# A change to a kernel

A Trainium2 kernel in Tile for eight cores. Each change is traced through the code before it is run; then its result is given, and at the end why.

## The inputs

From the reference program:

~~~python
D_MODEL = 1024
BATCH = 1
SEQ = 128
DEPTH = 2
DEC_BATCH = 1
DEC_SEQ = 1024
PAST_LEN = 128
GRID_W = 64
N_MIXERS = 2
EXPAND = 2
D_INNER = EXPAND * D_MODEL
N_HEADS = 8
HEAD_DIM = D_INNER // (2 * N_HEADS)
V_DIM = 2 * HEAD_DIM
AXIS_DIM = HEAD_DIM // 2
ROPE_BASE = 10000.0
N_FOURIER_GROUPS = 8
FOURIER_GROUP_DIM = D_INNER // N_FOURIER_GROUPS
N_FOURIER_LAYERS = (DEPTH + 1) // 2
N_ATTN_LAYERS = DEPTH // 2
Q_BLOCK = 128
EPS = 1e-6
LAMBDA_STD = 0.1
kernel_name = 'hybrid_fnet_diffattn_dit_step'
_drawn_inputs = setup_float32
def setup_float32(seed: int = 0) -> dict:
    key = jax.random.key(0)
    ks = jax.random.split(key, 19)
    nrm = jax.random.normal
    f32 = jnp.float32
    return {
        'x_prompt': nrm(ks[0], (BATCH, SEQ, D_MODEL), f32),
        'x_sample': nrm(ks[1], (DEC_BATCH, DEC_SEQ, D_MODEL), f32),
        'cache_k': nrm(ks[2], (DEC_BATCH, N_ATTN_LAYERS, PAST_LEN, N_HEADS, 2 * HEAD_DIM), f32),
        'cache_v': nrm(ks[3], (DEC_BATCH, N_ATTN_LAYERS, PAST_LEN, N_HEADS, V_DIM), f32),
        'c': nrm(ks[4], (DEC_BATCH, D_MODEL), f32),
        'c_ctx': nrm(ks[5], (D_MODEL,), f32),
        'norm_g': 1.0 + 0.01 * nrm(ks[6], (DEPTH, D_MODEL), f32),
        'w_ada': 0.5 * D_MODEL ** -0.5 * nrm(ks[7], (DEPTH, D_MODEL, 3 * D_MODEL), f32),
        'b_ada': 0.01 * nrm(ks[8], (DEPTH, 3 * D_MODEL), f32),
        'w_in_fourier': D_MODEL ** -0.5 * nrm(ks[9], (N_FOURIER_LAYERS, D_MODEL, 2 * D_INNER), f32),
        'w_out_fourier': D_INNER ** -0.5 * nrm(ks[10], (N_FOURIER_LAYERS, D_INNER, D_MODEL), f32),
        'w_in_attn': D_MODEL ** -0.5 * nrm(ks[11], (N_ATTN_LAYERS, D_MODEL, 4 * D_INNER), f32),
        'w_out_attn': D_INNER ** -0.5 * nrm(ks[12], (N_ATTN_LAYERS, D_INNER, D_MODEL), f32),
        'lam_q1': LAMBDA_STD * nrm(ks[13], (N_ATTN_LAYERS, HEAD_DIM), f32),
        'lam_k1': LAMBDA_STD * nrm(ks[14], (N_ATTN_LAYERS, HEAD_DIM), f32),
        'lam_q2': LAMBDA_STD * nrm(ks[15], (N_ATTN_LAYERS, HEAD_DIM), f32),
        'lam_k2': LAMBDA_STD * nrm(ks[16], (N_ATTN_LAYERS, HEAD_DIM), f32),
        'subln_g': 1.0 + 0.01 * nrm(ks[17], (N_ATTN_LAYERS, V_DIM), f32),
        'final_norm_g': 1.0 + 0.01 * nrm(ks[18], (D_MODEL,), f32),
    }
def setup_float32(seed=0):
    import zlib
    import numpy as np
    out = dict(_drawn_inputs(seed))
    spreads = {}
    factors = {'cache_k': 7.531,
     'cache_v': 6.55,
     'norm_g': 5.907,
     'b_ada': 4.032,
     'lam_q1': 64.0,
     'lam_k1': 64.0,
     'lam_q2': 7.231,
     'lam_k2': 7.907,
     'subln_g': 63.831,
     'final_norm_g': 32.638}
    for name, (base, spread) in spreads.items():
        noise = np.random.default_rng([zlib.crc32(name.encode()), seed]).standard_normal(out[name].shape)
        drawn = base * np.exp(spread * noise) if base else spread * noise
        out[name] = __import__('jax').numpy.asarray(drawn.astype(out[name].dtype))
    for name, factor in factors.items():
        out[name] = (out[name] * factor).astype(out[name].dtype)
    return out
def setup_inputs():
    return {k: jnp.asarray(v).astype(jnp.bfloat16) for k, v in setup_float32(0).items()}
~~~

## The kernel

This version passes the check below.

~~~python
import math
import numpy as np
import concourse.bass as bass
from concourse import mybir
G = [list(range(8))]
BF = mybir.dt.bfloat16
F16 = mybir.dt.float16
F32 = mybir.dt.float32
AF = mybir.ActivationFunctionType
OP = mybir.AluOpType
AX = mybir.AxisListType
EPS = 1e-6
LAM_INIT = 0.8 - 0.6 * math.exp(-0.3)
def input_shard_spec():
    eight = ("core_a", "core_b", "hbm")
    return {
        "w_ada": (None, None, eight),
        "cache_k": (None, None, None, eight, None),
        "cache_v": (None, None, None, eight, None),
    }
def _tables():
    c = np.arange(256)
    def cs(f, a, b, n):
        return f(2 * np.pi * ((a[:, None] * b[None, :]) % n) / n)
    kc = np.arange(129)
    cc = cs(np.cos, c, kc, 256)
    ss = cs(np.sin, c, kc, 256)
    tp = np.concatenate([cc, ss], 1) / 1024.0
    tm = np.concatenate([cc, -ss], 1) / 1024.0
    t = np.stack([tp, tm], 0).reshape(2, 2, 128, 258).transpose(2, 0, 1, 3)
    m = np.arange(512)
    n = np.arange(512)
    cn = cs(np.cos, m, n, 1024).reshape(4, 128, 512).transpose(1, 0, 2)
    sn = cs(np.sin, m, n, 1024).reshape(4, 128, 512).transpose(1, 0, 2)
    seq = np.stack([cn, sn], 1)
    mp = np.arange(128)
    sc = math.sqrt(1024.0 / 128.0)
    seqp = np.stack([cs(np.cos, mp, mp, 128) * sc, cs(np.sin, mp, mp, 128) * sc], 1)
    alt = ((-1.0) ** np.arange(514))[None, :]
    rows = np.repeat(np.arange(16), 64)
    cols = np.tile(np.arange(64), 16)
    inv = 10000.0 ** (-np.arange(0, 64, 2) / 64.0)
    ar, ac = rows[:, None] * inv, cols[:, None] * inv
    ang = np.concatenate([ar, ar, ac, ac], -1).T
    rope = np.stack([np.cos(ang), np.sin(ang)], 1)
    rot = np.zeros((128, 128))
    for a in (0, 64):
        for j in range(32):
            rot[a + 32 + j, a + j] = -1.0
            rot[a + j, a + 32 + j] = 1.0
    eye = np.eye(128)
    f16 = lambda x: np.ascontiguousarray(x).astype(np.float16)
    return dict(
        t=f16(t.reshape(128, -1)),
        seq=f16(seq.reshape(128, -1)),
        seqp=f16(seqp.reshape(128, -1)),
        alt=f16(alt),
        altc=f16(np.repeat(((-1.0) ** np.arange(128))[:, None], 2, 1)),
        rope=f16(rope.reshape(128, -1)),
        re=f16(np.concatenate([rot, eye], 1)),
        eye32=np.eye(128, dtype=np.float32),
    )
def kernel(tc, ins, outs):
    nc = tc.nc
    V, S, PE, PL, SP = nc.vector, nc.scalar, nc.tensor, nc.gpsimd, nc.sync
    T = {k: nc.inline_tensor(v, name="tab_" + k) for k, v in _tables().items()}
    from contextlib import ExitStack
    with ExitStack() as es:
        pool = es.enter_context(tc.sbuf_pool(name="main", bufs=1))
        p0g = tc.sbuf_pool(name="p0", bufs=1)
        p0 = p0g.__enter__()
        cst = p0.tile([128, 2, 8], BF, name="cst")
        S.dma_start(out=cst[:, 0, :], in_=ins["c_ctx"].rearrange("(p k) -> p k", k=8))
        S.dma_start(out=cst[:, 1, :], in_=ins["c"][0].rearrange("(p k) -> p k", k=8))
        re = pool.tile([128, 256], F16, name="re")
        S.dma_start(out=re[:], in_=T["re"][:, :])
        wada = [p0.tile([128, 8, 384], BF, name=f"wada{l}") for l in range(2)]
        SP.dma_start(out=wada[0][:], in_=ins["w_ada"][0].rearrange("(p k) c -> p k c", k=8))
        xs_ = ins["x_sample"][0].rearrange("(n t) c -> t n c", t=128)
        xt = p0.tile([128, 9, 1024], BF, name="xt")
        for a in (0, 2):
            SP.dma_start(out=xt[:, a : a + 2, :], in_=xs_[:, a : a + 2, :])
        rows = p0.tile([74, 128], BF, name="rows")
        S.dma_start(out=rows[0:16, :], in_=ins["norm_g"].rearrange("l (k p) -> (l k) p", p=128))
        S.dma_start(out=rows[16:64, :], in_=ins["b_ada"].rearrange("l (k p) -> (l k) p", p=128))
        S.dma_start(out=rows[64:72, :], in_=ins["final_norm_g"].rearrange("(k p) -> k p", p=128))
        S.dma_start(out=rows[72:74, :], in_=ins["subln_g"][0].rearrange("(k p) -> k p", p=128))
        pid = SP.partition_id()
        wf = p0.tile([128, 8, 512], BF, name="wf")
        wfi = ins["w_in_fourier"][0].rearrange("(k p) c -> p k c", p=128)
        SP.dma_start(out=wf[:, :, 0:256], in_=wfi[:, :, bass.ds(pid * 256, 256)])
        warm = pool.tile([128, 1], F32, name="warm")
        V.memset(warm[:], 0.0)
        S.activation(warm[:], warm[:], AF.Exp)
        rot, eye = re[:, 0:128], re[:, 128:256]
        eyeb = pool.tile([128, 128], BF, name="eyeb")
        V.tensor_copy(eyeb[:], eye)
        ones = pool.tile([128, 128], BF, name="ones")
        V.memset(ones[:], 1.0)
        epsb = pool.tile([128, 1], F32, name="epsb")
        V.memset(epsb[:], EPS)
        mhalf = pool.tile([128, 80], F32, name="mhalf")
        V.memset(mhalf[:], -0.5)
        ps1 = tc.psum_pool(name="ps1", bufs=8)
        psp = ps1.__enter__()
        def bank(dt=F32, shape=(128, 512)):
            return psp.tile(list(shape), dt, name="acc", tag="acc")
        def allgather(dst, src, stream=None, pat="R p f -> S p R f"):
            with tc.collective(replica_groups=G, shared_outs=[dst], sems=1, stream=stream) as cc:
                (r,) = cc.sems
                inc = cc.remote_dma_broadcast_einops(dst, src, remote_sem=r, repeat=pat)
                cc.wait_inc(r, inc, acquire=[dst])
        def alltoall(dst, src, stream=None, pat="R p S f -> S p R f"):
            with tc.collective(replica_groups=G, shared_outs=[dst], sems=1, stream=stream) as cc:
                (r,) = cc.sems
                inc = cc.remote_dma_broadcast_einops(dst, src, remote_sem=r, rearrange=pat)
                cc.wait_inc(r, inc, acquire=[dst])
        cth = p0.tile([128, 2, 8], F32, name="cth")
        S.activation(cth[:], cst[:], AF.Tanh, scale=0.5)
        chi = p0.tile([128, 8, 2], F16, name="chi")
        V.scalar_tensor_tensor(chi[:].rearrange("p k c -> p c k"), cth[:], 1.0, cst[:], op0=OP.add, op1=OP.mult)
        def ada(l):
            a_ps = bank(F32, (128, 6))
            for j in range(3):
                for k in range(8):
                    PE.matmul(
                        a_ps[:, 2 * j : 2 * j + 2], wada[l][:, k, j * 128 : (j + 1) * 128], chi[:, k, :],
                        start=(k == 0), stop=(k == 7),
                    )
            am = pool.tile([128, 6], F32, name=f"am{l}")
            V.tensor_scalar(am[:], a_ps[:], 0.5, None, OP.mult)
            aa = pool.tile([128, 8, 6], F32, name=f"aa{l}")
            allgather(aa[:], am[:])
            return aa
        def params(l, aa):
            m = pool.tile([128, 24, 2], F32, name=f"m{l}")
            V.tensor_tensor(
                m[:], aa[:].rearrange("p r (j c) -> p (r j) c", c=2),
                gT[:, 16 + 24 * l : 40 + 24 * l].unsqueeze(2).to_broadcast([128, 24, 2]), op=OP.add,
            )
            gn = pool.tile([128, 8, 2], F32, name=f"gn{l}")
            V.scalar_tensor_tensor(
                gn[:], m[:, 8:16, :], 1.0, gT[:, 8 * l : 8 * l + 8].unsqueeze(2).to_broadcast([128, 8, 2]),
                op0=OP.add, op1=OP.mult,
            )
            return m[:, 0:8, :], gn, m[:, 16:24, :]
        ss = pool.tile([128, 9], F32, name="ss")
        ms = pool.tile([128, 9], F32, name="ms")
        rvx = pool.tile([128, 9], F32, name="rvx")
        xnA = pool.tile([128, 5, 1024], F16, name="xnA", tag="gA")
        xnB = pool.tile([128, 4, 1024], F16, name="xnB", tag="gB")
        xn = [xnA[:, 0:2], xnA[:, 2:4], xnB[:, 0:2], xnB[:, 2:4], xnA[:, 4:5]]
        def normalize(g):
            t0, t1 = 2 * g, min(2 * g + 2, 9)
            for t in range(t0, t1):
                if t % 2 == 0:
                    sq = p0.tile([128, 1024], BF, name="sqa", tag="sqa", bufs=1)
                    S.activation(sq[:], xt[:, t, :], AF.Square, accum_out=ss[:, t : t + 1])
                else:
                    sq = p0.tile([128, 1024], BF, name="sqv", tag="sqv", bufs=1)
                    V.scalar_tensor_tensor(
                        sq[:], xt[:, t, :], 1.0, xt[:, t, :], op0=OP.mult, op1=OP.mult, accum_out=ss[:, t : t + 1]
                    )
            V.tensor_scalar(ms[:, t0:t1], ss[:, t0:t1], 1.0 / 1024, EPS, OP.mult, OP.add)
            PL.tensor_tensor(rvx[:, t0:t1], ms[:, t0:t1], mhalf[:, 0 : t1 - t0], op=OP.pow)
            for t in range(t0, t1):
                V.tensor_scalar(xn[g][:, t - t0, :], xt[:, t, :], rvx[:, t : t + 1], None, OP.mult)
        hAB = pool.tile([128, 2, 8, 512], F16, name="hAB", tag="hAB")
        hA, hB = hAB[:, 0], hAB[:, 1]
        hP = pool.tile([128, 8, 128], F16, name="hP", tag="hP", bufs=1)
        normalize(0)
        normalize(1)
        aa0 = ada(0)
        def hold(dst, after):
            PL.tensor_copy(dst, after)
        late = aa0[:, 7, 0:2]
        for a in (4, 6):
            hold(xt[:, a, 0:2], late)
            SP.dma_start(out=xt[:, a : a + 2, :], in_=xs_[:, a : a + 2, :])
        hold(wf[:, 0, 256:258], late)
        SP.dma_start(out=wf[:, :, 256:512], in_=wfi[:, :, bass.ds(pid * 256 + 2048, 256)])
        hold(xt[:, 8, 0:2], late)
        SP.dma_start(out=xt[:, 8, :], in_=ins["x_prompt"][0])
        tt = p0.tile([128, 2, 2, 258], F16, name="tt")
        hold(tt[:, 0, 0, 0:2], late)
        SP.dma_start(out=tt[:].rearrange("p a b c -> p (a b c)"), in_=T["t"][:, :])
        seq = p0.tile([128, 2, 4, 512], F16, name="seq")
        hold(seq[:, 0, 0, 0:2], late)
        SP.dma_start(out=seq[:].rearrange("p a b c -> p (a b c)"), in_=T["seq"][:, :])
        seqp = p0.tile([128, 2, 128], F16, name="seqp")
        hold(seqp[:, 0, 0:2], late)
        SP.dma_start(out=seqp[:].rearrange("p a b -> p (a b)"), in_=T["seqp"][:, :])
        alt = p0.tile([1, 514], F16, name="alt")
        hold(alt[:, 0:2], late[0:1])
        SP.dma_start(out=alt[:], in_=T["alt"][:, :])
        altc = p0.tile([128, 2], F16, name="altc")
        hold(altc[:, 0:2], late)
        SP.dma_start(out=altc[:], in_=T["altc"][:, :])
        hold(wada[1][:, 0, 0:2], late)
        SP.dma_start(out=wada[1][:], in_=ins["w_ada"][1].rearrange("(p k) c -> p k c", k=8))
        xa = p0.tile([80, 1024], BF, name="xa")
        xb = p0.tile([64, 1024], BF, name="xb")
        hold(xa[:, 0:2], late[0:80])
        SP.dma_start(out=xa[0:64, :], in_=ins["x_sample"][0][bass.ds(pid * 64, 64), :])
        SP.dma_start(out=xa[64:80, :], in_=ins["x_prompt"][0][bass.ds(pid * 16, 16), :])
        hold(xb[:, 0:2], late[0:64])
        for q in range(4):
            SP.dma_start(out=xb[16 * q : 16 * q + 16, :], in_=ins["x_sample"][0][bass.ds(pid * 16 + 512 + 128 * q, 16), :])
        wof = pool.tile([128, 16, 1024], BF, name="wof", tag="W32")
        for q in range(4):
            hold(wof[:, 4 * q, 0:2], late)
            SP.dma_start(out=wof[:, 4 * q : 4 * q + 4, :], in_=ins["w_out_fourier"][0].rearrange("(k p) c -> p k c", p=128)[:, 4 * q : 4 * q + 4, :])
        wa = pool.tile([128, 8, 4, 256], BF, name="wa", tag="W16")
        wai = ins["w_in_attn"][0].rearrange("(k p) c -> p k c", p=128)
        def load_wa(j, after):
            hold(wa[:, 0, j, 0:2], after)
            SP.dma_start(out=wa[:, :, j], in_=wai[:, :, bass.ds(pid * 256 + 2048 * j, 256)])
        rope = pool.tile([128, 2, 1024], F16, name="rope")
        hold(rope[:, 0, 0:2], late)
        SP.dma_start(out=rope[:].rearrange("p a b -> p (a b)"), in_=T["rope"][:, :])
        ck = pool.tile([128, 256], BF, name="ck")
        hold(ck[:, 0:2], late)
        SP.dma_start(out=ck[:], in_=ins["cache_k"][0, 0, :, 0, :])
        lamv = pool.tile([128, 4, 128], BF, name="lamv")
        hold(lamv[:, 0, 0:2], late)
        for j, nm in enumerate(("lam_q1", "lam_k1", "lam_q2", "lam_k2")):
            SP.dma_start(out=lamv[:, j, :], in_=ins[nm][0].partition_broadcast(128))
        subr = pool.tile([128, 256], BF, name="subr")
        hold(subr[:, 0:2], late)
        SP.dma_start(out=subr[:], in_=ins["subln_g"][0].partition_broadcast(128))
        eye32 = pool.tile([128, 128], F32, name="eye32")
        hold(eye32[:, 0:2], late)
        SP.dma_start(out=eye32[:], in_=T["eye32"][:, :])
        r_ps = bank(BF, (128, 74))
        PE.transpose(r_ps[:], rows[:], eyeb[0:74, 0:74])
        gT = pool.tile([128, 74], F32, name="gT")
        V.tensor_copy(gT[:], r_ps[:])
        par = [params(0, aa0)]
        def mod0(dst, k, src, cond, n):
            sh, gn, _ = par[0]
            if n == 1 or k % 2:
                S.activation(
                    dst[:, k, :], src, AF.Identity, scale=gn[:, k, cond : cond + 1], bias=sh[:, k, cond : cond + 1]
                )
            else:
                V.tensor_scalar(
                    dst[:, k, :], src, gn[:, k, cond : cond + 1], sh[:, k, cond : cond + 1], OP.mult, OP.add
                )
        def modulate0(dst, gs, cond):
            n = sum(2 if g < 4 else 1 for g in gs)
            for k in range(8):
                ps = bank(F16, (128, n, 128))
                for j in range(n):
                    PE.transpose(ps[:, j, :], xn[gs[j // 2]][:, j % 2, k * 128 : (k + 1) * 128], eye)
                mod0(dst, k, ps[:].rearrange("p a b -> p (a b)"), cond, n)
        modulate0(hA, (0, 1), 1)
        uT = p0.tile([128, 2, 512], F16, name="uT")
        uR = p0.tile([128, 2, 514], F16, name="uR")
        uP = p0.tile([128, 2, 128], F16, name="uP")
        gS = p0.tile([128, 2, 1024], F16, name="gS")
        gP = p0.tile([128, 2, 128], F16, name="gP")
        V.memset(uR[:, :, 0:1], 0.0)
        def silu2(dst, src, n, p):
            th = p.tile([128, 512], F16, name="th", tag="th", bufs=2)
            S.activation(th[:, :n], src, AF.Tanh, scale=0.5)
            V.scalar_tensor_tensor(dst, th[:, :n], 1.0, src, op0=OP.add, op1=OP.mult)
        def project0(ci, h):
            ps = bank()
            hh = (hA, hB)[h]
            for k in range(8):
                PE.matmul(ps[:], wf[:, k, ci * 128 : (ci + 1) * 128], hh[:, k, :], start=(k == 0), stop=(k == 7))
            if ci >= 2:
                silu2(gS[:, ci - 2, h * 512 : (h + 1) * 512], ps[:], 512, p0)
            elif h == 0:
                S.copy(uT[:, ci, :], ps[:])
            else:
                V.tensor_copy(uR[:, ci, 1:513], ps[:, ::-1])
        def project0p():
            psP = bank(F32, (128, 4, 128))
            for ci in range(4):
                for k in range(8):
                    PE.matmul(psP[:, ci, :], wf[:, k, ci * 128 : (ci + 1) * 128], hP[:, k, :], start=(k == 0), stop=(k == 7))
            V.tensor_copy(uP[:], psP[:, 0:2, :])
            silu2(gP[:].rearrange("p a b -> p (a b)"), psP[:, 2:4, :].rearrange("p a b -> p (a b)"), 256, p0)
        for ci in range(4):
            project0(ci, 0)
        normalize(2)
        normalize(3)
        modulate0(hB, (2, 3), 1)
        project0(0, 1)
        project0(1, 1)
        normalize(4)
        modulate0(hP, (4,), 0)
        project0p()
        x0T = pool.tile([128, 8, 144], F32, name="x0T")
        NT = (80, 64)
        OFF = (0, 80)
        def transpose_x0(h, src):
            n = NT[h]
            p2 = bank(BF, (128, 8, n))
            for k in range(8):
                PE.transpose(p2[:, k, :], src[:, k * 128 : (k + 1) * 128], eyeb[:n, :n])
            S.copy(x0T[:, :, OFF[h] : OFF[h] + n], p2[:])
        lp = pool.tile([128, 2, 128], F32, name="lp")
        V.tensor_tensor(lp[:, 0], lamv[:, 0], lamv[:, 1], op=OP.mult)
        V.tensor_tensor(lp[:, 1], lamv[:, 2], lamv[:, 3], op=OP.mult)
        ls = pool.tile([128, 2], F32, name="ls")
        V.tensor_reduce(ls[:], lp[:], AX.X, OP.add)
        le = pool.tile([128, 2], F32, name="le")
        S.activation(le[:], ls[:], AF.Exp)
        nlam = pool.tile([128, 1], F32, name="nlam")
        V.tensor_tensor(nlam[:], le[:, 1:2], le[:, 0:1], op=OP.subtract)
        V.tensor_scalar(nlam[:], nlam[:], -LAM_INIT, None, OP.add)
        A = p0.tile([128, 4, 512], F16, name="A")
        def spread(dst, src, parts):
            sv = src.rearrange("p (a b) -> p a b", a=2)
            dv = dst.rearrange("p (a b) -> p a b", a=4)
            V.tensor_copy(dv[:parts, 0:4:2, :], sv[:parts, :, 0:128])
            S.copy(dv[:parts, 1:4:2, :], sv[:parts, :, 128:0:-1])
        def channel_dft():
            for i in range(4):
                ps = bank(F32, (128, 258))
                for ct in range(2):
                    PE.matmul(ps[:], uT[:, ct, 128 * i : 128 * i + 128], tt[:, 0, ct, :], start=(ct == 0), stop=False)
                for ct in range(2):
                    PE.matmul(ps[:], uR[:, ct, 128 * i : 128 * i + 128], tt[:, 1, ct, :], start=False, stop=(ct == 1))
                spread(A[:, i, :], ps[:], 128)
            ps = bank(F32, (1, 258))
            for ct in range(2):
                PE.matmul(ps[:], uR[:, ct, 512:513], tt[:, 0, ct, :], start=(ct == 0), stop=(ct == 1))
            spread(Am[:], ps[:], 1)
            ps = bank(F32, (128, 258))
            for ct in range(2):
                PE.matmul(ps[:], uP[:, ct, :], tt[:, 0, ct, :], start=(ct == 0), stop=(ct == 1))
            spread(AP_[:], ps[:], 128)
        Am = p0.tile([1, 512], F16, name="Am")
        AP_ = p0.tile([128, 512], F16, name="AP_")
        channel_dft()
        P1, P2, Q1, Q2 = bank(), bank(), bank(), bank()
        for b_, (ps, c0, cs_) in enumerate(((Q1, 256, 1), (P1, 0, 0), (Q2, 384, 1), (P2, 128, 0))):
            for i in range(4):
                PE.matmul(ps[:], A[:, i, c0 : c0 + 128], seq[:, cs_, i, :], start=(i == 0), stop=(cs_ == 1 and i == 3))
            if cs_ == 0:
                PE.matmul(ps[:], Am[:, c0 : c0 + 128], alt[:, 0:512], start=False, stop=True)
        pm = bank(F32, (128, 2))
        for j in range(2):
            for i in range(4):
                PE.matmul(pm[:, j : j + 1], A[:, i, 128 * j : 128 * j + 128], altc[:, 0:1], start=(i == 0), stop=False)
            PE.matmul(pm[:, j : j + 1], Am[:, 128 * j : 128 * j + 128], alt[:, 0:1], start=False, stop=True)
        fP, fQ = bank(F32, (128, 2, 128)), bank(F32, (128, 2, 128))
        for j in range(2):
            PE.matmul(fP[:, j, :], AP_[:, 128 * j : 128 * j + 128], seqp[:, 0, :], start=True, stop=True)
            PE.matmul(fQ[:, j, :], AP_[:, 256 + 128 * j : 384 + 128 * j], seqp[:, 1, :], start=True, stop=True)
        project0(2, 1)
        project0(3, 1)
        transpose_x0(0, xa)
        transpose_x0(1, xb)
        oA = p0.tile([128, 8, 2, 80], F16, name="oA")
        oB = p0.tile([128, 8, 2, 64], F16, name="oB")
        qs = p0.tile([128, 2, 512], F16, name="qs")
        qP = p0.tile([128, 2, 128], F16, name="qP")
        S.copy(qP[:], fQ[:])
        dP = p0.tile([128, 2, 128], F16, name="dP")
        V.tensor_tensor(dP[:, 0], fP[:, 0], qP[:, 0], op=OP.subtract)
        V.tensor_tensor(dP[:, 1], fP[:, 1], qP[:, 1], op=OP.add)
        for j in range(2):
            V.tensor_tensor(
                oA[:, :, j, 64:80], dP[:, j].rearrange("p (r t) -> p r t", r=8),
                gP[:, j].rearrange("p (r t) -> p r t", r=8), op=OP.mult,
            )
        S.copy(qs[:, 0], Q1[:])
        S.copy(qs[:, 1], Q2[:])
        d = p0.tile([128, 2, 512], F16, name="d")
        e = p0.tile([128, 2, 512], F16, name="e")
        for j, ps in enumerate((P1, P2)):
            V.tensor_tensor(d[:, j], ps[:], qs[:, j], op=(OP.subtract, OP.add)[j])
            V.tensor_tensor(
                oA[:, :, j, 0:64], d[:, j].rearrange("p (r t) -> p r t", r=8),
                gS[:, j, 0:512].rearrange("p (r t) -> p r t", r=8), op=OP.mult,
            )
        rA = p0.tile([128, 8, 160], F16, name="rA")
        alltoall(rA[:], oA[:].rearrange("p s j t -> p s (j t)"), "x")
        for j in (1, 0, 2):
            load_wa(j, rA[:, 7, 0:2])
        for j, ps in enumerate((P1, P2)):
            V.tensor_copy(e[:, j, 0:1], pm[:, j : j + 1])
            V.tensor_tensor(e[:, j, 1:512], ps[:, 511:0:-1], qs[:, j, 511:0:-1], op=(OP.add, OP.subtract)[j])
            V.tensor_tensor(
                oB[:, :, j, :].rearrange("p r (q t) -> p q r t", q=4), e[:, j].rearrange("p (q r t) -> p q r t", q=4, r=8),
                gS[:, j, 512:1024].rearrange("p (q r t) -> p q r t", q=4, r=8), op=OP.mult,
            )
        rB = p0.tile([128, 8, 128], F16, name="rB")
        alltoall(rB[:], oB[:].rearrange("p s j t -> p s (j t)"), "y")
        load_wa(3, rB[:, 7, 0:2])
        par.append(params(1, ada(1)))
        x1T = pool.tile([128, 8, 144], F32, name="x1T")
        h1m = [pool.tile([128, 8, 80], F16, name="h1A"), pool.tile([128, 8, 64], F16, name="h1B")]
        h1g = [pool.tile([128, 8, 640], F16, name="hgA", tag="gA"), pool.tile([128, 8, 512], F16, name="hgB", tag="gB")]
        ones32 = pool.tile([80, 128], F32, name="ones32")
        V.memset(ones32[:], 1.0)
        SEG = {0: (0, 80, ((0, 64, 1), (64, 80, 0))), 1: (80, 64, ((0, 64, 1),)), 2: (80, 48, ((0, 48, 1),)), 3: (128, 16, ((0, 16, 1),))}
        def outproj(ch, ct, w, src, gate, xin, xout, sq, getbank):
            off, n, parts = SEG[ch]
            r = src[:].rearrange("p r (j t) -> p (r j) t", j=2)
            ps = getbank(F32, (128, n))
            for k in range(16):
                PE.matmul(ps[:], w[:, k, ct * 128 : (ct + 1) * 128], r[:, k, :], start=(k == 0), stop=(k == 15))
            for a, b, cond in parts:
                V.scalar_tensor_tensor(
                    xout[:, ct, off + a : off + b], ps[:, a:b], gate[:, ct, cond : cond + 1],
                    xin[:, ct, off + a : off + b], op0=OP.mult, op1=OP.add,
                )
            S.activation(sq[:, ct, 0:n], xout[:, ct, off : off + n], AF.Square)
        def rstd(ch, sq, getbank, p):
            n = SEG[ch][1]
            st = getbank(F32, (80, 1))
            for k in range(8):
                PE.matmul(st[:n], sq[:, k, 0:n], ones[:, 0:1], start=(k == 0), stop=(k == 7))
            ms = p.tile([80, 1], F32, name="oms1", tag="oms1", bufs=2)
            S.activation(ms[:n], st[:n], AF.Sqrt, bias=epsb[:n], scale=1.0 / 1024)
            rv = p.tile([80, 1], F32, name="orv1", tag="orv1", bufs=2)
            V.reciprocal(rv[:n], ms[:n])
            return rv
        wsq = pool.tile([128, 1], F32, name="wsq")
        V.tensor_scalar(wsq[:], gS[:, 1, 1023:1024], 0.0, 1.0, OP.mult, OP.add)
        S.activation(wsq[:], wsq[:], AF.Sqrt)
        gt1 = par[1][2]
        for h, src in enumerate((rA, rB)):
            n = NT[h]
            sqx = pool.tile([128, 8, 80], BF, name="sqx", tag="sqx", bufs=2)
            for ct in range(8):
                outproj(h, ct, wof, src, par[0][2], x0T, x1T, sqx, bank)
            rv = rstd(h, sqx, bank, pool)
            dv = pool.tile([80, 80], F32, name="dv", tag="dv", bufs=2)
            V.tensor_scalar(dv[:n, :n], eye[:n, :n], rv[:n], None, OP.mult)
            bc = bank(F32, (128, n))
            PE.matmul(bc[:], ones32[:n, :], dv[:n, :n], start=True, stop=True)
            for q in range(2):
                V.tensor_tensor(
                    h1m[h][:, 4 * q : 4 * q + 4], x1T[:, 4 * q : 4 * q + 4, OFF[h] : OFF[h] + n],
                    bc[:].unsqueeze(1).to_broadcast([128, 4, n]), op=OP.mult,
                )
            allgather(h1g[h][:], h1m[h][:].rearrange("p k t -> p (k t)"), "xy"[h])
            if h == 1:
                S.activation(wsq[:], wsq[:], AF.Exp)
        p0g.__exit__(None, None, None)
        p1 = es.enter_context(tc.sbuf_pool(name="p1", bufs=1, reuse_waits="tile"))
        getbank = [bank]
        def bank2(dt=F32, shape=(128, 512)):
            return getbank[0](dt, shape)
        vt = p1.tile([128, 9, 256], BF, name="vt")
        SP.dma_start(out=vt[:, 8, :], in_=ins["cache_v"][0, 0, :, 0, :])
        woa = pool.tile([128, 16, 1024], BF, name="woa", tag="W32")
        hAB = pool.tile([128, 2, 8, 512], F16, name="hAB1", tag="hAB")
        hA, hB = hAB[:, 0], hAB[:, 1]
        hP = pool.tile([128, 8, 128], F16, name="hP", tag="hP", bufs=1)
        def modulate1(dst, src, cond, split=False):
            sh, gn, _ = par[1]
            for k in range(8):
                o = dst[:, k, :].rearrange("p (r t) -> p r t", r=8)
                i = src[:, :, k, :]
                if split:
                    o = dst[:, k, :].rearrange("p (q r t) -> p r q t", q=4, r=8)
                    i = i.rearrange("p r (q t) -> p r q t", q=4)
                if k % 3 == 1:
                    S.activation(
                        o, i, AF.Identity, scale=gn[:, k, cond : cond + 1], bias=sh[:, k, cond : cond + 1]
                    )
                else:
                    V.tensor_scalar(
                        o, i, gn[:, k, cond : cond + 1], sh[:, k, cond : cond + 1], OP.mult, OP.add
                    )
        hgA = h1g[0][:].rearrange("p r (k t) -> p r k t", k=8)
        hgB = h1g[1][:].rearrange("p r (k t) -> p r k t", k=8)
        modulate1(hA, hgA[:, :, :, 0:64], 1)
        kT = p1.tile([128, 2, 1152], F16, name="kT")
        qT = p1.tile([128, 2, 1024], F16, name="qT")
        kP = p1.tile([128, 2, 128], F16, name="kP")
        qPr = p1.tile([128, 2, 128], F16, name="qPr")
        vP = p1.tile([128, 256], BF, name="vP")
        sg = p1.tile([128, 9, 256], BF, name="sg")
        kvo = p1.tile([128, 512], BF, name="kvo")
        SC = 128.0 ** -0.5
        subs = p1.tile([128, 256], F32, name="subs")
        PL.tensor_scalar(subs[:], subr[:], 0.5 * (1.0 - LAM_INIT), None, OP.mult)
        ckh = p1.tile([128, 256], F16, name="ckh")
        V.tensor_copy(ckh[:], ck[:])
        ckp = bank2(F16, (128, 2, 128))
        for c in range(2):
            PE.transpose(ckp[:, c, :], ckh[:, c * 128 : (c + 1) * 128], eye)
        V.tensor_copy(kT[:, :, 1024:1152], ckp[:])
        pending = []
        def flush():
            while pending:
                pending.pop(0)()
        def project_qk(h, which, c):
            src = (hA, hB)[h]
            dst = (qT, kT)[which]
            ps = bank2()
            for k in range(8):
                PE.matmul(ps[:], wa[:, k, which, c * 128 : (c + 1) * 128], src[:, k, :], start=(k == 0), stop=(k == 7))
            raw = p1.tile([128, 512], F16, name="raw", tag="raw", bufs=3)
            S.activation(raw[:], ps[:], AF.Copy, scale=(SC if which == 0 else 1.0))
            sl = slice(h * 512, h * 512 + 512)
            xc = p1.tile([128, 512], F16, name="xc", tag="xc", bufs=3)
            xs = p1.tile([128, 512], F16, name="xs", tag="xs", bufs=3)
            V.tensor_tensor(xs[:], raw[:], rope[:, 1, sl], op=OP.mult)
            V.tensor_tensor(xc[:], raw[:], rope[:, 0, sl], op=OP.mult)
            flush()
            def finish():
                p2 = bank2()
                PE.matmul(p2[:], rot, xs[:], start=True, stop=True)
                V.tensor_tensor(dst[:, c, sl], p2[:], xc[:], op=OP.add)
            pending.append(finish)
        def project_vg(i, lhs):
            ps = bank2()
            for k in range(8):
                PE.matmul(ps[:], lhs(k), wa[:, k, 2:4, :].rearrange("p a b -> p (a b)"), start=(k == 0), stop=(k == 7))
            th = p1.tile([128, 256], F16, name="tg", tag="tg", bufs=2)
            S.activation(th[:], ps[:, 256:512], AF.Tanh, scale=0.5)
            if i == 8:
                V.tensor_copy(vP[:], ps[:, 0:256])
                V.tensor_copy(kvo[:, 256:512], ps[:, 0:256])
            else:
                V.tensor_copy(vt[:, i, :], ps[:, 0:256])
            s2 = p1.tile([128, 256], F16, name="s2", tag="s2", bufs=2)
            V.scalar_tensor_tensor(s2[:], th[:], 1.0, ps[:, 256:512], op0=OP.add, op1=OP.mult)
            PL.tensor_tensor(sg[:, i, :], s2[:], subs[:], op=OP.mult)
            flush()
        aoA = p1.tile([128, 8, 2, 80], BF, name="aoA")
        aoB = [p1.tile([128, 8, 2, 48], BF, name="aoB1"), p1.tile([128, 8, 2, 16], BF, name="aoB2")]
        st_ = {}
        def region(i, c):
            if i == 8:
                return st_["ps8"][:, c, :]
            return sbig[c][:, 0:1152]
        def scores(i, c):
            if not 0 <= i <= 8:
                return
            if i == 8:
                if c == 0:
                    st_["ps8"] = bank2(F32, (128, 2, 128))
                PE.matmul(region(i, c), qPr[:, c, :], kP[:, c, :], start=True, stop=True)
            else:
                jobs = ((0, 512, 0), (512, 512, 512), (1024, 128, 1024))
                for a, n, ka in jobs:
                    PE.matmul(
                        region(i, c)[:, a : a + n], qT[:, c, i * 128 : (i + 1) * 128], kT[:, c, ka : ka + n],
                        start=True, stop=True,
                    )
            nm = p1.tile([128, 1], F32, name="nm", tag="nm", bufs=4)
            V.tensor_reduce(nm[:], region(i, c), AX.X, OP.max, negate=True)
            st_[("nm", i, c)] = nm
        def expo(i, c):
            if not 0 <= i <= 8:
                return
            w = 128 if i == 8 else 1152
            p = p1.tile([128, 1152], BF, name="p", tag="p", bufs=4)
            z = p1.tile([128, 1], F32, name="z", tag="z", bufs=6)
            S.activation(p[:, 0:w], region(i, c), AF.Exp, bias=st_.pop(("nm", i, c))[:], accum_out=z[:])
            st_[("p", i, c)] = (p, z)
        def diag(i, c):
            if not 0 <= i <= 8:
                return
            p, z = st_[("p", i, c)]
            r = p1.tile([128, 1], F32, name="r", tag="r", bufs=6)
            V.reciprocal(r[:], z[:])
            dg = p1.tile([128, 128], BF, name="dg", tag="dg", bufs=5)
            PL.tensor_scalar(dg[:], eyeb[:], r[:], 1.0 if c == 0 else nlam[:], OP.mult, OP.mult)
            st_[("d", i, c)] = (p, dg)
        def combine(i, part):
            if not 0 <= i <= 8:
                return
            nt = 1 if i == 8 else 9
            (p0_, d0), (p1_, d1) = st_[("d", i, 0)], st_[("d", i, 1)]
            if part == 0:
                st_[("a", i)] = p1.tile([128, 9, 128], BF, name="aT", tag="aT", bufs=2)
            aT = st_[("a", i)]
            a, b = 4 * part, min(4 * part + 4, nt)
            ps = bank2(F32, (128, 4, 128))
            for t in range(a, b):
                PE.matmul(ps[:, t - a, :], p0_[:, t * 128 : (t + 1) * 128], d0[:], start=True, stop=False)
                PE.matmul(ps[:, t - a, :], p1_[:, t * 128 : (t + 1) * 128], d1[:], start=False, stop=True)
            S.copy(aT[:, a:b, :], ps[:, 0 : b - a, :])
        def value(i):
            if not 0 <= i <= 8:
                return
            nt = 1 if i == 8 else 9
            aT = st_.pop(("a", i))
            o = bank2(F32, (128, 256))[:]
            for t in range(nt):
                PE.matmul(o, aT[:, t, :], vP[:] if i == 8 else vt[:, t, :], start=(t == 0), stop=(t == nt - 1))
            st_[("o", i)] = o
        def head_out(i):
            if not 0 <= i <= 8:
                return
            o = st_.pop(("o", i))
            sq = p1.tile([128, 256], BF, name="osq", tag="osq", bufs=2)
            ss = p1.tile([128, 1], F32, name="oss", tag="oss", bufs=4)
            S.activation(sq[:], o, AF.Square, accum_out=ss[:])
            og = p1.tile([128, 256], BF, name="og", tag="og", bufs=3)
            V.tensor_tensor(og[:], o, sg[:, i, :], op=OP.mult)
            ms = p1.tile([128, 1], F32, name="oms", tag="oms", bufs=4)
            V.tensor_scalar(ms[:], ss[:], 1.0 / 256, EPS, OP.mult, OP.add)
            rv = p1.tile([128, 1], F32, name="orv", tag="orv", bufs=4)
            PL.tensor_tensor(rv[:], ms[:], mhalf[:, 0:1], op=OP.pow)
            dr = p1.tile([128, 128], BF, name="dr", tag="dr", bufs=3)
            (V if i == 7 else PL).tensor_scalar(dr[:], eyeb[:], rv[:], None, OP.mult)
            st_[("g", i)] = og, dr
        def store(i):
            if not 0 <= i <= 8:
                return
            og, dr = st_.pop(("g", i))
            tp = bank2(F32, (128, 2, 128))
            for j in range(2):
                PE.matmul(tp[:, j, :], og[:, j * 128 : (j + 1) * 128], dr[:], start=True, stop=True)
            if i == 8:
                V.tensor_copy(aoA[:, :, :, 64:80], tp[:].rearrange("p j (r t) -> p r j t", r=8))
            elif i < 4:
                V.tensor_copy(aoA[:, 2 * i : 2 * i + 2, :, 0:64], tp[:].rearrange("p j (r t) -> p r j t", r=2))
            else:
                q = (i - 4) % 3
                V.tensor_copy(
                    aoB[i // 7][:, :, :, 16 * q : 16 * q + 16], tp[:].rearrange("p j (r t) -> p r j t", r=8)
                )
        for which in (1, 0):
            for c in range(2):
                project_qk(0, which, c)
        modulate1(hP, hgA[:, :, :, 64:80], 0)
        psP = bank2(F32, (128, 4, 128))
        for which in range(2):
            for c in range(2):
                for k in range(8):
                    PE.matmul(
                        psP[:, 2 * which + c, :], wa[:, k, which, c * 128 : (c + 1) * 128], hP[:, k, :], start=(k == 0), stop=(k == 7),
                    )
        flush()
        S.activation(qPr[:], psP[:, 0:2, :], AF.Copy, scale=SC)
        V.tensor_copy(kP[:], psP[:, 2:4, :])
        project_vg(8, lambda k: hP[:, k, :])
        kpn = bank2(F16, (128, 256))
        for c in range(2):
            PE.transpose(kpn[:, c * 128 : (c + 1) * 128], kP[:, c, :], eye)
        V.tensor_copy(kvo[:, 0:256], kpn[:])
        for i in range(2):
            project_vg(i, lambda k, i=i: hA[:, k, i * 128 : (i + 1) * 128])
        for c in range(2):
            scores(8, c)
            expo(8, c)
            diag(8, c)
        for i in range(2, 4):
            project_vg(i, lambda k, i=i: hA[:, k, i * 128 : (i + 1) * 128])
        combine(8, 0)
        value(8)
        head_out(8)
        modulate1(hB, hgB, 1, True)
        for c in range(2):
            project_qk(1, 1, c)
        store(8)
        flush()
        for q in range(4):
            hold(woa[:, 4 * q, 0:2], hB[:, 7, 0:2])
            SP.dma_start(out=woa[:, 4 * q : 4 * q + 4, :], in_=ins["w_out_attn"][0].rearrange("(k p) c -> p k c", p=128)[:, 4 * q : 4 * q + 4, :])
        kvg = pool.tile([128, 8, 512], BF, name="kvg", tag="gA")
        allgather(kvg[:], kvo[:])
        SP.dma_start(out=outs[2][0, 0], in_=kvg[:, :, 0:256])
        SP.dma_start(out=outs[3][0, 0], in_=kvg[:, :, 256:512])
        ps1.__exit__(None, None, None)
        ps2 = es.enter_context(tc.psum_pool(name="ps2", bufs=1, reuse_waits="tile"))
        getbank[0] = lambda dt, shape: ps2.tile(list(shape), dt, name="b2", tag="b2", bufs=2)
        sbig = [ps2.tile([128, 1536], F32, name=f"s{c}") for c in range(2)]
        scores(0, 0)
        scores(0, 1)
        expo(0, 0)
        diag(0, 0)
        expo(0, 1)
        scores(1, 0)
        for i in range(4):
            project_vg(4 + i, lambda k, i=i: hB[:, k, i * 128 : (i + 1) * 128])
        for c in range(2):
            project_qk(1, 0, c)
        flush()
        ar = [p1.tile([128, 8, 2 * SEG[c][1]], BF, name=f"ar{c}") for c in (0, 2, 3)]
        ao = [aoA, aoB[0], aoB[1]]
        x2T = p1.tile([128, 8, 144], F32, name="x2T")
        sq2 = [p1.tile([128, 8, SEG[c][1]], BF, name=f"sq2{c}") for c in (0, 2, 3)]
        todo = []
        def exchange(z):
            alltoall(ar[z][:], ao[z][:].rearrange("p s j t -> p s (j t)"), "xyx"[z])
        def project_out(z, cts, gb=None):
            for ct in cts:
                outproj((0, 2, 3)[z], ct, woa, ar[z], gt1, x1T, x2T, sq2[z], gb or bank2)
        def spare(dt, shape):
            spare.n += 1
            j, c = spare.n % 3, (spare.n // 3) % spare.both
            return sbig[c][:, 512 * j : 512 * j + shape[1]]
        spare.n, spare.both = 0, 1
        def project_out_small(z):
            off, n, _ = SEG[(0, 2, 3)[z]]
            r = ar[z][:].rearrange("p r (j t) -> p (r j) t", j=2)
            sl = slice(off, off + n)
            tm = p1.tile([128, 8, n], F32, name=f"tm{z}")
            for q in range(2):
                ps = spare(F32, (128, 4 * n)).rearrange("p (c t) -> p c t", c=4)
                cs_ = slice(4 * q, 4 * q + 4)
                for c in range(4):
                    ct = 4 * q + c
                    for k in range(16):
                        PE.matmul(ps[:, c, :], woa[:, k, ct * 128 : (ct + 1) * 128], r[:, k, :], start=(k == 0), stop=(k == 15))
                V.tensor_tensor(tm[:, cs_], ps, gt1[:, cs_, 1:2].to_broadcast([128, 4, n]), op=OP.mult)
                V.tensor_tensor(x2T[:, cs_, sl], tm[:, cs_], x1T[:, cs_, sl], op=OP.add)
                S.activation(sq2[z][:, cs_], x2T[:, cs_, sl], AF.Square)
        def final(z):
            ch = (0, 2, 3)[z]
            off, n, _ = SEG[ch]
            rv = rstd(ch, sq2[z], spare, p1)
            y = p1.tile([80, 1024], BF, name=f"y{z}")
            xf = p1.tile([128, 8, 80], F32, name="xf", tag="xf", bufs=2)
            V.tensor_tensor(
                xf[:, :, :n], x2T[:, :, off : off + n], gT[:, 64:72].unsqueeze(2).to_broadcast([128, 8, n]), op=OP.mult
            )
            for q in range(2):
                tp = spare(F32, (80, 512)).rearrange("p (a b) -> p a b", a=4)
                for k in range(4):
                    PE.transpose(tp[:n, k, :], xf[:, 4 * q + k, :n], eye32[:])
                if q == 0:
                    V.tensor_scalar(y[:n, 0:512], tp[:n].rearrange("p a b -> p (a b)"), rv[:n], None, OP.mult)
                else:
                    S.activation(y[:n, 512:1024], tp[:n].rearrange("p a b -> p (a b)"), AF.Copy, scale=rv[:n])
            yg = (pool, pool, p1)[z].tile([80, 8, 1024], BF, name=f"yg{z}", tag=("W16", "hAB", "yg")[z])
            allgather(yg[:n], y[:n], (None, "y", "x")[z])
            if z == 0:
                SP.dma_start(out=outs[1][0][0:512].rearrange("(r t) c -> t r c", t=64), in_=yg[0:64])
                SP.dma_start(out=outs[0][0].rearrange("(r t) c -> t r c", t=16), in_=yg[64:80])
            else:
                for q in range(n // 16):
                    r0 = 512 + 128 * (q if z == 1 else 3)
                    SP.dma_start(
                        out=outs[1][0][r0 : r0 + 128].rearrange("(r t) c -> t r c", t=16), in_=yg[16 * q : 16 * q + 16]
                    )
        def warm_sqrt():
            w = p1.tile([128, 1], F32, name="wsq2")
            V.tensor_scalar(w[:], st_[("p", 7, 1)][1][:], 0.0, 1.0, OP.mult, OP.add)
            S.activation(w[:], w[:], AF.Sqrt)
        E = mybir.EngineType
        with tc.manual_schedule(engines={E.PE, E.Activation, E.DVE, E.Pool}):
            for i in range(9):
                cur = i if i < 8 else -1
                nxt = i + 1 if i < 7 else -1
                extra = {6: (0, 3), 7: (3, 8)}.get(i, (0, 0))
                extra = list(range(*extra))
                def fill():
                    if extra:
                        project_out(0, [extra.pop(0)], spare)
                diag(cur, 1)
                head_out(i - 1)
                scores(nxt, 1)
                expo(nxt, 0)
                diag(nxt, 0)
                combine(cur, 0)
                combine(cur, 1)
                fill()
                scores(i + 2 if i < 6 else -1, 0)
                combine(cur, 2)
                expo(nxt, 1)
                if i == 6:
                    warm_sqrt()
                fill()
                store(i - 1)
                value(cur)
                while extra:
                    fill()
                if i == 4:
                    exchange(0)
                if i == 7:
                    exchange(1)
        spare.both = 2
        exchange(2)
        final(0)
        project_out_small(1)
        project_out_small(2)
        final(1)
        final(2)
~~~

## The check

Each version is built for the chip and then run in the instruction-level simulator with its race detector on. The run must end, and the outputs must be finite and agree with the reference within bounds. A version can fail by a data race, a semaphore race, a deadlock, NaN or inf, wrong values, a read of memory that it has not written, or a refusal by the build. The simulator fills memory that was never written with NaN and refuses most reads of bytes that still belong to an earlier tile. Tile gives a tile its slot at its first write; tiles of one tag take their slots in the order in which the code first writes them, while other ready work may be reordered; a deadlock over slots is found when the kernel is built.

## Change 1, to the kernel above

~~~diff
--- before.py
+++ after.py
@@ -58,7 +58,6 @@
         altc=f16(np.repeat(((-1.0) ** np.arange(128))[:, None], 2, 1)),
         rope=f16(rope.reshape(128, -1)),
         re=f16(np.concatenate([rot, eye], 1)),
-        eye32=np.eye(128, dtype=np.float32),
     )
 def kernel(tc, ins, outs):
     nc = tc.nc
@@ -228,9 +227,6 @@
         subr = pool.tile([128, 256], BF, name="subr")
         hold(subr[:, 0:2], late)
         SP.dma_start(out=subr[:], in_=ins["subln_g"][0].partition_broadcast(128))
-        eye32 = pool.tile([128, 128], F32, name="eye32")
-        hold(eye32[:, 0:2], late)
-        SP.dma_start(out=eye32[:], in_=T["eye32"][:, :])
         r_ps = bank(BF, (128, 74))
         PE.transpose(r_ps[:], rows[:], eyeb[0:74, 0:74])
         gT = pool.tile([128, 74], F32, name="gT")
@@ -601,11 +597,16 @@
             og = p1.tile([128, 256], BF, name="og", tag="og", bufs=3)
             V.tensor_tensor(og[:], o, sg[:, i, :], op=OP.mult)
             ms = p1.tile([128, 1], F32, name="oms", tag="oms", bufs=4)
-            V.tensor_scalar(ms[:], ss[:], 1.0 / 256, EPS, OP.mult, OP.add)
             rv = p1.tile([128, 1], F32, name="orv", tag="orv", bufs=4)
-            PL.tensor_tensor(rv[:], ms[:], mhalf[:, 0:1], op=OP.pow)
             dr = p1.tile([128, 128], BF, name="dr", tag="dr", bufs=3)
-            (V if i == 7 else PL).tensor_scalar(dr[:], eyeb[:], rv[:], None, OP.mult)
+            if i in (6, 7):
+                S.activation(ms[:], ss[:], AF.Sqrt, bias=epsb[:], scale=1.0 / 256)
+                V.reciprocal(rv[:], ms[:])
+                V.tensor_scalar(dr[:], eyeb[:], rv[:], None, OP.mult)
+            else:
+                V.tensor_scalar(ms[:], ss[:], 1.0 / 256, EPS, OP.mult, OP.add)
+                PL.tensor_tensor(rv[:], ms[:], mhalf[:, 0:1], op=OP.pow)
+                PL.tensor_scalar(dr[:], eyeb[:], rv[:], None, OP.mult)
             st_[("g", i)] = og, dr
         def store(i):
             if not 0 <= i <= 8:
@@ -666,7 +667,8 @@
         SP.dma_start(out=outs[2][0, 0], in_=kvg[:, :, 0:256])
         SP.dma_start(out=outs[3][0, 0], in_=kvg[:, :, 256:512])
         ps1.__exit__(None, None, None)
-        ps2 = es.enter_context(tc.psum_pool(name="ps2", bufs=1, reuse_waits="tile"))
+        ps2g = tc.psum_pool(name="ps2", bufs=1, reuse_waits="tile")
+        ps2 = ps2g.__enter__()
         getbank[0] = lambda dt, shape: ps2.tile(list(shape), dt, name="b2", tag="b2", bufs=2)
         sbig = [ps2.tile([128, 1536], F32, name=f"s{c}") for c in range(2)]
         scores(0, 0)
@@ -690,18 +692,13 @@
         def project_out(z, cts, gb=None):
             for ct in cts:
                 outproj((0, 2, 3)[z], ct, woa, ar[z], gt1, x1T, x2T, sq2[z], gb or bank2)
-        def spare(dt, shape):
-            spare.n += 1
-            j, c = spare.n % 3, (spare.n // 3) % spare.both
-            return sbig[c][:, 512 * j : 512 * j + shape[1]]
-        spare.n, spare.both = 0, 1
         def project_out_small(z):
             off, n, _ = SEG[(0, 2, 3)[z]]
             r = ar[z][:].rearrange("p r (j t) -> p (r j) t", j=2)
             sl = slice(off, off + n)
             tm = p1.tile([128, 8, n], F32, name=f"tm{z}")
             for q in range(2):
-                ps = spare(F32, (128, 4 * n)).rearrange("p (c t) -> p c t", c=4)
+                ps = bank2(F32, (128, 4, n))[:]
                 cs_ = slice(4 * q, 4 * q + 4)
                 for c in range(4):
                     ct = 4 * q + c
@@ -713,20 +710,17 @@
         def final(z):
             ch = (0, 2, 3)[z]
             off, n, _ = SEG[ch]
-            rv = rstd(ch, sq2[z], spare, p1)
+            rv = rstd(ch, sq2[z], bank2, p1)
             y = p1.tile([80, 1024], BF, name=f"y{z}")
-            xf = p1.tile([128, 8, 80], F32, name="xf", tag="xf", bufs=2)
+            xf = p1.tile([128, 8, 80], BF, name="xf", tag="xf", bufs=2)
             V.tensor_tensor(
                 xf[:, :, :n], x2T[:, :, off : off + n], gT[:, 64:72].unsqueeze(2).to_broadcast([128, 8, n]), op=OP.mult
             )
-            for q in range(2):
-                tp = spare(F32, (80, 512)).rearrange("p (a b) -> p a b", a=4)
-                for k in range(4):
-                    PE.transpose(tp[:n, k, :], xf[:, 4 * q + k, :n], eye32[:])
-                if q == 0:
-                    V.tensor_scalar(y[:n, 0:512], tp[:n].rearrange("p a b -> p (a b)"), rv[:n], None, OP.mult)
-                else:
-                    S.activation(y[:n, 512:1024], tp[:n].rearrange("p a b -> p (a b)"), AF.Copy, scale=rv[:n])
+            tp = bank2(BF, (80, 8, 128))
+            for k in range(8):
+                PE.transpose(tp[:n, k, :], xf[:, k, :n], eyeb[:])
+            V.tensor_scalar(y[:n, 0:512], tp[:n, 0:4].rearrange("p a b -> p (a b)"), rv[:n], None, OP.mult)
+            S.activation(y[:n, 512:1024], tp[:n, 4:8].rearrange("p a b -> p (a b)"), AF.Copy, scale=rv[:n])
             yg = (pool, pool, p1)[z].tile([80, 8, 1024], BF, name=f"yg{z}", tag=("W16", "hAB", "yg")[z])
             allgather(yg[:n], y[:n], (None, "y", "x")[z])
             if z == 0:
@@ -744,38 +738,40 @@
             S.activation(w[:], w[:], AF.Sqrt)
         E = mybir.EngineType
         with tc.manual_schedule(engines={E.PE, E.Activation, E.DVE, E.Pool}):
-            for i in range(9):
-                cur = i if i < 8 else -1
-                nxt = i + 1 if i < 7 else -1
-                extra = {6: (0, 3), 7: (3, 8)}.get(i, (0, 0))
-                extra = list(range(*extra))
-                def fill():
-                    if extra:
-                        project_out(0, [extra.pop(0)], spare)
-                diag(cur, 1)
+            for i in range(7):
+                nxt = i + 1
+                diag(i, 1)
                 head_out(i - 1)
                 scores(nxt, 1)
                 expo(nxt, 0)
                 diag(nxt, 0)
-                combine(cur, 0)
-                combine(cur, 1)
-                fill()
+                if i == 5:
+                    exchange(0)
+                combine(i, 0)
+                combine(i, 1)
                 scores(i + 2 if i < 6 else -1, 0)
-                combine(cur, 2)
+                combine(i, 2)
                 expo(nxt, 1)
-                if i == 6:
-                    warm_sqrt()
-                fill()
                 store(i - 1)
-                value(cur)
-                while extra:
-                    fill()
-                if i == 4:
-                    exchange(0)
-                if i == 7:
-                    exchange(1)
-        spare.both = 2
-        exchange(2)
+                value(i)
+            warm_sqrt()
+            diag(7, 1)
+            head_out(6)
+            ps2g.__exit__(None, None, None)
+            ps3 = es.enter_context(tc.psum_pool(name="ps3", bufs=1, reuse_waits="tile"))
+            getbank[0] = lambda dt, shape: ps3.tile(list(shape), dt, name="b3", tag="b3", bufs=8)
+            project_out(0, range(0, 3))
+            for part in range(3):
+                combine(7, part)
+            project_out(0, range(3, 4))
+            store(6)
+            value(7)
+            exchange(1)
+            project_out(0, range(4, 6))
+            head_out(7)
+            store(7)
+            exchange(2)
+            project_out(0, range(6, 8))
         final(0)
         project_out_small(1)
         project_out_small(2)
~~~

### Trace

1. The diff, hunk by hunk.
- The table `eye32`, its SBUF tile, its `hold` and its DMA go.
- `head_out`: for tiles 6 and 7, `ms` comes from an ACT `Sqrt` with `bias=epsb[:]`, and `rv` and `dr` come from DVE. The others keep the Pool `pow`. Tags `oms`, `orv` and `dr` stay.
- `ps2` is entered by hand as `ps2g`, outside the `ExitStack`.
- `spare` goes. `project_out_small` and `rstd` take `bank2` tiles.
- `final`: `xf` turns BF, and one BF tile `(80, 8, 128)` holds eight transposes against `eyeb`.
- The loop has 7 trips and `exchange(0)` sits inside trip 5. After it, `ps2` closes, `ps3` opens with tag `b3` and 8 buffers, and the tail is written out, with `exchange(2)` and all of `project_out(0, ...)` inside the manual schedule.

2. Names removed. Does any line still use `eye32` or `spare`? `eye32` was read only by the old `PE.transpose(..., eye32[:])`. `spare` was used in `fill`, `project_out_small`, `final` and `spare.both = 2`. All four uses are gone. The removed `hold` ordered only its own load, so no other buffer loses a wait.

3. Loop trips.
- Before the loop: `scores(0,0)`, `scores(0,1)`, `expo(0,0)`, `diag(0,0)`, `expo(0,1)`, `scores(1,0)`.
- Trip 0: `diag(0,1)`, `scores(1,1)`, `expo(1,0)`, `diag(1,0)`, combine of 0, `scores(2,0)`, `expo(1,1)`, `value(0)`.
- Trip 3: `head_out(2)`, `scores(4,1)`, `expo(4,0)`, combine of 3, `scores(5,0)`, `store(2)`, `value(3)`.
- Trip 5 ends its score work with `scores(7,0)`.
- Trip 6: `head_out(5)`, `scores(7,1)`, `expo(7,0)`, `diag(7,0)`, combine of 6, `expo(7,1)`, `store(5)`, `value(6)`.

Then `warm_sqrt` reads `st_[("p", 7, 1)][1]`, which `expo(7,1)` has filled. `diag(7,1)` and `head_out(6)` follow. Every tile from 0 to 7 gets both scores, both exponentials, both diagonals, three combines, one value, one head and one store. Tile 8 was finished earlier, and `aoA[:, :, :, 64:80]` was written by `store(8)`.

4. Exchanges. Is a source incomplete when sent? `exchange(0)` in trip 5 needs stores 0 to 3, and `store(3)` is in trip 4. `exchange(1)` needs columns 0:16, 16:32 and 32:48 of `aoB[0]`, from `q = (i - 4) % 3` for i = 4, 5, 6. `store(6)` stands just before `value(7)` and `exchange(1)`. `exchange(2)` needs `aoB[1]`, since 7 // 7 = 1, and follows `store(7)`. Stream order stays "x": exchange 0, exchange 2, final 2, and "y": exchange 1, final 1. Each of the three exchanges is traced after its sources.

5. Can the manual order close a cycle? PE reaches `project_out(0, range(0, 3))` and waits for `ar[0]`. That needs only peers' `exchange(0)`, whose inputs precede it on every queue. `combine(7, ...)` stands behind it, but nothing in exchange 0 needs tile 7. `project_out(0, range(6, 8))` also needs `ar[0]` only. `head_out(7)` now has no Pool instruction, so a Pool wait connected with exchange 1 could not hold it. Exchange 2 needs `store(7)`, which needs `value(7)` and `head_out(7)`, all issued before it. No edge runs backwards.

6. The PSUM handover. `ps2` holds 2 banks of `b2` plus 2 x 3 banks of `s0` and `s1`, 8 in all; `ps3` wants 8 of 1 bank. Is a `ps2` tile still read after its exit? `s0` and `s1` are last read by `expo(7,0)` and `expo(7,1)` in trip 6. `o` of tile 6 is last read by the Square and the product in `head_out(6)`, before the exit. `store(5)` was in trip 6, and `store(6)` takes `b3`. `p`, `z`, `dg` and `aT` live in SBUF. `bank2` looks up `getbank[0]` at the call, so later callers reach `ps3`. `reuse_waits="tile"` leaves the dependence on old readers to Tile. `ps1` was closed in the same LIFO position, and `ps2g` is the innermost PSUM pool.

7. Slots of `b3` in the tail: project 0 to 2 are allocations 1 to 3, combine(7) 4 to 6, project 3 is 7, store 6 is 8, value 7 is 9, projects 4 and 5 are 10 and 11, store 7 is 12, projects 6 and 7 are 13 and 14. Allocation 9 can reuse project 0's bank, whose DVE reader precedes. `o` of tile 7 stays live across 10 and 11 only and is freed by `head_out(7)`. Eight slots cannot run out with one long-lived tile.

8. SBUF rings. `p` has 4 slots: (6,0), (6,1), (7,0), (7,1). The last is written in trip 6 by `expo(7,1)`, after the combines of 5 and 6. `dg` has 5 with three live. `dr` has 3, and tile 5's is read by `store(5)` before `head_out(6)`. `og` has 3. `z` and `r` have 6. No first write waits on a reader that stands later.

9. The new statistics. sqrt(ss/256 + EPS), then its reciprocal, equals the power -0.5. `epsb` is a filled `[128, 1]` F32 tile, `ss` and `ms` are the same shape, and the DVE scalar `rv` is F32. The dependent ACT read of the accumulator is close to a case where the Trainium skill's DVE page reports stale values without a semaphore, an accumulator output used as the next op's `scale` operand. Both accesses are to the tracked tile `oss`, whose dependence Tile generates. All Exp work is before `warm_sqrt`.

10. The final transpose. Input `xf[:, k, :n]` is BF, `eyeb` is BF `[128, 128]`, and the output is BF `[n, 128]`. The tile needs 8 x 128 x 2 = 2048 bytes, exactly one bank. Output k starts at 256k bytes with an even run of 128, so the paired-word rule of the Trainium skill's PSUM page leaves each element at its address. Earlier transposes are not accumulated upon, so clearing bits keeps their data.

11. Do DVE and ACT collide now that `tp[:n, 0:4]` and `tp[:n, 4:8]` share a bank? The old code used two banks. Both are one tile, and Tile serializes two engines on one bank within a tensor. The reads are ordered, at a cost in time.

12. `project_out_small`: n = 48 gives 4 x 48 x 4 = 768 bytes, and n = 16 gives 256. Each of the four column groups finishes its 16 matmuls before the next `start=True`, so a cleared bit touches only finished sums. `rstd` takes `(80, 1)` and slices `[:n]` with n = 80, 48, 16.

13. Precision. Rounding `x2T * g` to BF adds a relative error of about 2^-9 before `y` is itself rounded to BF. The sum of squares still comes from `x2T`. The added error is of the size of the output's own rounding.

14. Weighing. No missing writer, stale reader or cycle appears. The riskiest new access is the first `b3` write into banks of `s0`, `s1` or tile 6's `o`. It is closed by `head_out(6)` and both `expo(7, ...)` standing before `ps2g.__exit__`, with Tile's reuse waits between. A small doubt remains over closing a pool within `manual_schedule`, which no printed line shows to be wrong. The forecast is a pass.

Verdict before the run: it passes the check (chance of passing: 87 in 100).

### Result

The version passed the check.

## Why change 1 passed

A near version deadlocked:

~~~text
concourse.bass_interp.DeadlockException: Deadlock detected!
Core 0, ins I-2069, BassTilePoolBoundary (release boundary of pool ps2) from kernel.py::758 deadlocked waiting for instruction I-2139, InstActivation from kernel.py::596 to complete in instruction I-2069
Core 0, ins I-2069, BassTilePoolBoundary (release boundary of pool ps2) from kernel.py::758 deadlocked waiting for instruction I-2141, InstTensorTensor from kernel.py::598 to complete in instruction I-2069
Core 0, ins I-2069, BassTilePoolBoundary (release boundary of pool ps2) from kernel.py::758 deadlocked waiting for instruction I-3126, BassTileRelease from test.py::544 to start in instruction I-2069
[cut]
~~~

From that version to this one:

~~~diff
--- before.py
+++ after.py
@@ -756,10 +756,10 @@
                 value(i)
             warm_sqrt()
+            diag(7, 1)
+            head_out(6)
             ps2g.__exit__(None, None, None)
             ps3 = es.enter_context(tc.psum_pool(name="ps3", bufs=1, reuse_waits="tile"))
             getbank[0] = lambda dt, shape: ps3.tile(list(shape), dt, name="b3", tag="b3", bufs=8)
             project_out(0, range(0, 3))
-            diag(7, 1)
-            head_out(6)
             for part in range(3):
                 combine(7, part)
~~~

The place that could most easily have broken is the hand-over of PSUM from `ps2` to `ps3` inside `tc.manual_schedule`, where ACT and DVE keep the written order. Tile 6's `o` is a `ps2` tile. Its last readers are in `head_out(6)`: the Square activation and `V.tensor_tensor(og[:], o, ...)`. Here `head_out(6)` stands before `ps2g.__exit__(None, None, None)`, so both readers precede every instruction that needs a `b3` bank.

The near version closed the pool and issued `project_out(0, range(0, 3))` before `head_out(6)`. Its message shows the release boundary of `ps2`, I-2069, waiting for an InstActivation (I-2139), an InstTensorTensor (I-2141) and a BassTileRelease (I-3126). By the hunk headers, lines 596 and 598 of the file are that Square and that product, and line 758 of the near version is the exit of `ps2g`. The likely rest of the cycle is in the code: the ACT and DVE instructions of `outproj` stood ahead of them on their queues, waited for matmuls into `ps3` tiles, and those waited for the boundary.

The rule comes from the message together with the fixed order in the code: a pool's boundary waits for the last reader of each of its tiles, so inside `tc.manual_schedule` that reader must not stand, on its engine, behind instructions that depend on tiles of a next pool on the same banks. Of the other `ps2` tiles, `s0` and `s1` are last read by `expo(7, 0)` and `expo(7, 1)`, inside the loop, and the remaining `b2` tiles are read by `combine(6, ...)`, `store(5)` and earlier work, also before the exit.

On a chip. No chip run of this version is shown, and a pass in the simulator leaves that open.

The trace in hindsight. The forecast was right. Step 6 decided it: it asked whether a `ps2` tile is still read after the exit and closed that with `head_out(6)` before the exit, the very order the near version reversed.

Step 5 is false where it says "`project_out(0, range(6, 8))` also needs `ar[0]` only". Those two are allocations 13 and 14 of `b3`, so with 8 slots they reuse slots of earlier tiles, likely those freed by the copies in `combine(7, 1)` and `combine(7, 2)`; they also read `woa` and `x1T`. These all precede, so the finding stands.

Step 14's doubt over closing a pool within `manual_schedule` rested on the builder's behaviour; the pass settles it for this order.

To carry over. When a PSUM pool is closed and another opened inside a manually ordered section, check that the last reader of every tile in the old pool stands before the first instruction on the same engine that depends on a tile of the new pool.
